# A change to a kernel

A Trainium2 kernel in raw Bass. Each change is traced through the code before it is run; then its result is given, and at the end why.

## The inputs

From the reference program:

~~~python
D_MODEL = 2048
BATCH = 1
SEQ = 128
DEPTH = 2
DEC_BATCH = 1
DEC_SEQ = 128
PAST_LEN = 128
GRID_W = 64
HEAD_DIM = 128
H_A = 6
H_B = 6
KV_B = 2
REP_B = H_B // KV_B
G_C = 4
C_GROUP = 128
W_A = H_A * HEAD_DIM
W_B = H_B * HEAD_DIM
W_C = G_C * C_GROUP
MIX_WIDTH = W_A + W_B + W_C
NA_ROWS = 8
NA_COLS = 16
WIN = 128
BLK = 128
CHUNK = 128
D_FF = -(-8 * D_MODEL // (3 * 256)) * 256
N_MOD = 6
ROPE_BASE = 10000.0
NORM_EPS = 1e-6
ATTN_SCALE = HEAD_DIM ** -0.5
Q_A = 0
K_A = Q_A + W_A
V_A = K_A + W_A
Q_B = V_A + W_A
K_B = Q_B + W_B
V_B = K_B + KV_B * HEAD_DIM
U_C = V_B + KV_B * HEAD_DIM
V_C = U_C + W_C
IN_WIDTH = V_C + W_C
kernel_name = 'hybrid_prefix_diffusion_step'
_drawn_inputs = setup_inputs
def setup_inputs(seed: int = 0) -> dict:
    key = jax.random.key(seed)
    ks = jax.random.split(key, 26)
    def nrm(k, shape, s):
        return jax.random.normal(k, shape, jnp.float32) * s
    D = D_MODEL
    return {
        'x_prompt': nrm(ks[0], (BATCH, SEQ, D), 1.0),
        'x_sample': nrm(ks[1], (DEC_BATCH, DEC_SEQ, D), 1.0),
        'cache_a_k': nrm(ks[2], (DEC_BATCH, DEPTH, H_A, PAST_LEN, HEAD_DIM), 1.0),
        'cache_a_v': nrm(ks[3], (DEC_BATCH, DEPTH, H_A, PAST_LEN, HEAD_DIM), 1.0),
        'cache_b_k': nrm(ks[4], (DEC_BATCH, DEPTH, KV_B, PAST_LEN, HEAD_DIM), 1.0),
        'cache_b_v': nrm(ks[5], (DEC_BATCH, DEPTH, KV_B, PAST_LEN, HEAD_DIM), 1.0),
        'c': nrm(ks[6], (DEC_BATCH, D), 1.0),
        'c_ctx': nrm(ks[7], (D,), 1.0),
        'mod_w': nrm(ks[8], (DEPTH, D, N_MOD * D), 0.5 * D ** -0.5),
        'mod_b': nrm(ks[9], (DEPTH, N_MOD * D), 0.02),
        'norm_mix_pre': 1.0 + nrm(ks[10], (DEPTH, D), 0.05),
        'norm_mix_post': 1.0 + nrm(ks[11], (DEPTH, D), 0.05),
        'norm_ffn_pre': 1.0 + nrm(ks[12], (DEPTH, D), 0.05),
        'norm_ffn_post': 1.0 + nrm(ks[13], (DEPTH, D), 0.05),
        'w_in': nrm(ks[14], (DEPTH, D, IN_WIDTH), D ** -0.5),
        'w_out': nrm(ks[15], (DEPTH, MIX_WIDTH, D), MIX_WIDTH ** -0.5),
        'rpb_a': nrm(ks[16], (DEPTH, H_A, 2 * NA_ROWS - 1, 2 * NA_COLS - 1), 0.3),
        'sink_b': nrm(ks[17], (DEPTH, KV_B, REP_B), 1.0),
        'gmlp_ln_g': 1.0 + nrm(ks[18], (DEPTH, W_C), 0.05),
        'gmlp_ln_b': nrm(ks[19], (DEPTH, W_C), 0.02),
        'gmlp_w': nrm(ks[20], (DEPTH, G_C, CHUNK, CHUNK), CHUNK ** -0.5),
        'gmlp_b': 1.0 + nrm(ks[21], (DEPTH, G_C, CHUNK), 0.1),
        'w_gate': nrm(ks[22], (DEPTH, D, D_FF), D ** -0.5),
        'w_up': nrm(ks[23], (DEPTH, D, D_FF), D ** -0.5),
        'w_down': nrm(ks[24], (DEPTH, D_FF, D), D_FF ** -0.5),
    }
def setup_inputs(seed=0):
    import zlib
    import numpy as np
    out = dict(_drawn_inputs(seed))
    spreads = {}
    factors = {'norm_mix_post': 2.707,
     'norm_ffn_post': 2.92,
     'rpb_a': 5.05,
     'sink_b': 8.0,
     'gmlp_ln_g': 4.256,
     'gmlp_ln_b': 8.0,
     'cache_b_k': 2.89}
    for name, (base, spread) in spreads.items():
        noise = np.random.default_rng([zlib.crc32(name.encode()), seed]).standard_normal(out[name].shape)
        drawn = base * np.exp(spread * noise) if base else spread * noise
        out[name] = __import__('jax').numpy.asarray(drawn.astype(out[name].dtype))
    for name, factor in factors.items():
        out[name] = (out[name] * factor).astype(out[name].dtype)
    return out
~~~

## The kernel

This version passes the check below. Parts that the changes do not touch are left out, as marked.

~~~python
from contextlib import ExitStack
import numpy as np
import concourse.bass as bass
from concourse import mybir
F32 = mybir.dt.float32
F32R = mybir.dt.float32r
ALU = mybir.AluOpType
ACT = mybir.ActivationFunctionType
AX_X = mybir.AxisListType.X
P = 128
D = 2048
KD = D // P
DEPTH = 2
CH = 512
ND = D // CH
NH = 6
KVB = 2
GC = 4
W_IN = 4608
W_INC = W_IN // CH
Q_A, K_A, V_A, Q_B, K_B, V_B, U_C, V_C = 0, 768, 1536, 2304, 3072, 3328, 3584, 4096
# ... lines 22 to 24 left out
NMODC = 6 * D // CH
# ... lines 26 to 28 left out
GRID = 64
KB = 2
# ... lines 31 to 45 stand in the diff
    s += [("soft", 1), ("value", 1), ("score", 3), ("gate_c", 0), ("gate_c", 1)]
    s += [("mod",)] * (n_mods > 2)
# ... lines 48 to 53 left out
class Plan:
    def __init__(self):
        self.unit, self.mod, self.use = 0, 0, dict.fromkeys(BANKS, 0)
        self.fills, self.fill = dict.fromkeys(BANKS, 0), {}
        self.at = {}
# ... lines 59 to 63 left out
        for l in range(DEPTH):
# ... lines 65 to 88 left out
            if l + 1 < DEPTH:
                self.mark((l, "mod_pre_mix"))
                self.mods(MOD_PRE_MIX)
# ... lines 92 to 98 stand in the diff
        for b in banks:
            self.use[b] += n
# ... lines 101 to 107 left out
    def turn(self):
# ... lines 109 to 116 left out
    def gate(self, l, which):
        self.at[(l, "gate_uses", which)] = [[self.take(f"X{s}") for s in range(2)] for _ in range(ND)]
# ... lines 119 to 125 stand in the diff
            elif step[0] == "score":
                banks = [self.acc() for _ in score_banks(step[1])]
            elif step[0] == "value":
                banks = [self.turn() for _ in range(2 if step[1] < 2 else 3)] + [self.acc() for _ in range(2)]
            elif step[0] == "gate_c":
                banks = [self.acc()]
# ... lines 132 to 135 left out
def build_program(nc, a):
    plan = Plan()
# ... lines 138 to 143 stand in the diff
        def sb(name, shape, dt=F32, at=ctx):
# ... lines 145 to 164 stand in the diff
        gatev = sb("gatev", [P, KD, 2])
        ssq = sb("ssq", [P, 2, ND])
# ... lines 167 to 177 left out
        sil = sb("sil", [P, 2, CH], F32, ffn)
        xtmp = sb("xtmp", [P, 2, 4, P], F32, ffn)
# ... lines 180 to 196 stand in the diff
        msum = sb("msum", [P, 2])
        clear = sb("clear", [P, len(BANKS)])
# ... lines 199 to 205 left out
        PADW = 2 * GRID - 1
        rpb_pad = nc.dram_tensor("rpb_pad", [DEPTH * NH * 3, PADW], F32, kind="Internal").ap()
        rpb_rows = nc.dram_tensor("rpb_rows", [GRID, DEPTH * NH * 3, PADW], F32, kind="Internal").ap()
# ... lines 209 to 214 stand in the diff
        const_loaded = sem("const_loaded")
        x_loaded = sem("x_loaded")
        pad_cleared = sem("pad_cleared")
        pad_filled = sem("pad_filled")
        pad_copied = sem("pad_copied")
        att_loaded = sem("att_loaded")
        vrows_clear = sem("vrows_clear")
        silu_ready = sem("silu_ready")
        cond_ready = sem("cond_ready")
# ... lines 224 to 226 left out
        mrow_ready = sem("mrow_ready")
# ... lines 228 to 238 left out
        rope_ready = sem("rope_ready")
# ... lines 240 to 244 left out
        vn_ready = sem("vn_ready")
# ... lines 246 to 253 left out
        def mod_t(l, v):
            c = (l * 6 + v) * KD * 2
# ... lines 256 to 263 stand in the diff
        N_ATT = 12
        block = ctx.enter_context(nc.Block())
        @block.sync
        def _(sp):
            def piece(u, ph, src):
                if not (isinstance(u, int) and u * UNIT + ph < RING):
                    sp.wait_ge(lo_ready, u * UNIT + (ph - RING + 1))
                sp.dma_start(raw[:, ph % RING], src.rearrange("(t p) n -> p t n", p=P)).then_inc(
                    raw_landed[ph % RING], 16)
# ... lines 273 to 310 stand in the diff
                            chunk(i + u, a["w_down"][l], c0 * CH, i * CH)
                    else:
                        for i in range(ND):
                            chunk(u, a["w_down"][l], c0 * CH, i * CH, 2 * n, 2 * n * i)
# ... lines 315 to 321 stand in the diff
        def _(pool):
            own = [0]
            def link(ins):
                own[0] += 1
                ins.then_inc(pool_own, 1)
                pool.wait_ge(pool_own, own[0])
            def load(dst, src, s):
                pool.dma_start(dst, src).then_inc(s, 16)
# ... lines 330 to 354 left out
            for l in range(DEPTH):
# ... lines 356 to 359 left out
                load(ck[:, NH:, :], a["cache_b_k"][0, l].rearrange("h k d -> k h d"), att_loaded)
# ... lines 361 to 368 stand in the diff
                        first = (l * NH * 3 + kr - qr + 1) * PADW + GRID - 1
                        src = bass.AP(rpb_rows.tensor, first,
                                      [[DEPTH * NH * 3 * PADW - 1, GRID], [3 * PADW, NH], [1, GRID]])
                        load(bias[qr * GRID:(qr + 1) * GRID, :, kr * GRID:(kr + 1) * GRID], src, att_loaded)
                _, _, use = plan.at[(l, "win")]
                for b in ("A0", "A1"):
# ... lines 375 to 381 stand in the diff
                for i in range(2):
                    for j in range(2):
                        ins = pool.tensor_tensor(c5[:, j::2, i, :], z5[:, j::2, 1 - i, :],
                                                 sn[:, j:j + 1, i, :].broadcast_to([P, 8, 32]), ALU.mult)
# ... lines 386 to 392 stand in the diff
                for s in range(2):
# ... lines 394 to 401 left out
        def _(pe):
            def free(b, i):
# ... lines 404 to 410 stand in the diff
                    pe.wait_ge(lo_ready, u * UNIT + (ph + j + 1))
                    slot = (ph + j) % RING
                    for kb in range(KB):
                        k = j * KB + kb
                        if ready:
                            ready(k)
                        for s in range(2):
                            t = slice(s * P, (s + 1) * P)
                            for n, (xs, ws_) in enumerate([(lo, whi), (hi, wlo), (hi, whi)]):
# ... lines 420 to 434 stand in the diff
                for t in range(4):
                    mm = pe.matmul(bank["T"][:, 2 * t:2 * t + 2], mrow[:, t * P:(t + 1) * P], rsel[:],
                                   start=True, stop=True)
                mm.then_inc(filled["T"], 1)
            def turn(b, i, tiles, skip_free=False):
                free(b, i)
                for n, t in enumerate(tiles):
                    mm = pe.transpose(bank[b][:, n * P:(n + 1) * P], t, ident[:])
# ... lines 443 to 448 left out
            def xt_ready_at(l, which):
                def ready(k):
                    if k % 4 == 0:
                        pe.wait_ge(xt_ready, xt_count(l, which) - 8 + 2 * (k // 4 + 1))
                return ready
            def gates(l, which):
                pe.wait_ge(gate_ready, 2 * l + which + 1)
                for n, uses in enumerate(plan.at[(l, "gate_uses", which)]):
                    for s, (bk, i) in enumerate(uses):
# ... lines 458 to 467 stand in the diff
                        if s == 1 and b == 3:
                            pe.wait_ge(rope_ready, l + 1)
# ... lines 470 to 514 left out
                    elif kind == "gate_c":
# ... lines 516 to 520 left out
                        for g in range(GC):
                            mm = pe.matmul(bank[b][:, g * P:(g + 1) * P], wst[:, g, :],
# ... lines 523 to 532 left out
            for t in range(4):
# ... lines 534 to 549 stand in the diff
                got = attention(l)
                gates(l, 0)
                u, _, use = plan.at[(l, "out")]
# ... lines 553 to 556 left out
                with pe.Fori(0, ND // 2) as i:
                    dense(i * 2 + u, "A", i + use["A0"], xt_hi, xt_lo)
# ... lines 559 to 587 stand in the diff
                    if g == 1:
# ... lines 589 to 593 left out
                    u, _, use2 = plan.at[(l, "down", g)]
# ... lines 595 to 598 left out
                    else:
                        for i in range(ND):
                            p = "AB"[i % 2]
                            dense(u, p, use2[p + "0"] + i // 2, ht_hi, ht_lo, nk=4 * n, ph=2 * n * i, ready=hidden_ready)
# ... lines 603 to 613 stand in the diff
        def _(act):
            n_sq = [0]
            n_hi = [0]
            def split(u, ph):
                if past_end(u, ph):
                    return
                act.wait_ge(raw_landed[ph % RING], u * (16 * UNIT // RING) + 16 * (ph // RING + 1))
                if not (isinstance(u, int) and u * UNIT + ph < RING):
                    act.wait_ge(w_used, u * UNIT + (ph - RING + 1))
                act.copy(whi[:, ph % RING], raw[:, ph % RING]).then_inc(hi_ready, 1)
            def fill_of(b, i):
                act.wait_ge(filled[b], plan.fill.get((b, i), i + 1) if isinstance(i, int) else i + 1)
            def square(src, dst):
# ... lines 627 to 629 left out
                act.activation(junk[:], src, ACT.Square, accum_out=dst).then_inc(sq_ready, 1)
# ... lines 631 to 644 stand in the diff
                    act.wait_ge(x_loaded, 32)
# ... lines 646 to 671 left out
            def attention(l):
                for s in range(2):
                    if s == 0:
                        _, _, use = plan.at[(l, "win")]
# ... lines 676 to 685 stand in the diff
                        j = step[-1] if kind != "turn_ws" else 0
                        if b == "X0":
                            fill_of(b, i)
                            act.copy(dst[:, 4 * j:4 * j + 4, :], four(bank[b][:])).then_inc(freed[b], 1)
# ... lines 690 to 718 left out
                    elif kind == "turn_c":
                        s = step[1]
                        b, i = banks[0]
                        fill_of(b, i)
                        high(xt_hi[:, 12:16, s * P:(s + 1) * P], four(bank[b][:]))
            def exp_last(n):
                act.activation(esink[:, n, 0:1], nmax[:, n, 0:1], ACT.Copy).then_inc(exp_ready, 1)
            for j in range(LEAD):
                split(0, j)
# ... lines 728 to 743 stand in the diff
                for i in range(ND):
                    ahead(split, u + i)
                    act.wait_ge(w_used, (u + i + 1) * UNIT)
# ... lines 747 to 749 left out
                    for s in range(2):
                        b = f"{'AB'[i % 2]}{s}"
                        act.wait_ge(freed[b], use[b] + i // 2 + 2)
# ... lines 753 to 763 stand in the diff
                            act.wait_ge(freed["B1"], i + (use["B1"] + 1))
                        for s in range(2):
                            act.activation(sil[:, s, :], bank[f"A{s}"][:], ACT.Silu).then_inc(freed[f"A{s}"], 1)
                    def hidden_high(i):
                        for s in range(2):
                            act.wait_ge(filled[f"X{s}"], i + (use[f"X{s}"] + 1))
                            act.wait_ge(x_loaded, 32)
                            act.copy(ht_hi[:, bass.ds(i * 4, 4), s * P:(s + 1) * P],
                                     four(bank[f"X{s}"][:])).then_inc(ht_hi_ready, 1)
# ... lines 773 to 787 stand in the diff
                    u, _, use2 = plan.at[(l, "down", g)]
                    for i in range(ND):
# ... lines 790 to 795 left out
                        for s in range(2):
# ... lines 797 to 799 left out
                            elif g == 2:
                                act.wait_ge(freed[b], use2[b] + i // 2 + 2)
                                square(f[:, s, i * CH:(i + 1) * CH], ssq[:, s, i:i + 1])
# ... lines 803 to 809 stand in the diff
            n_hi = [0]
            def link(ins):
                own[0] += 1
                ins.then_inc(dve_own, 1)
                dve.wait_ge(dve_own, own[0])
            def split(u, ph):
                if past_end(u, ph):
                    return
                dve.wait_ge(hi_ready, u * UNIT + (ph + 1))
                if not (isinstance(u, int) and u * UNIT + ph < RING):
                    dve.wait_ge(w_used, u * UNIT + (ph - RING + 1))
                dve.tensor_tensor(wlo[:, ph % RING], raw[:, ph % RING], whi[:, ph % RING].bitcast(F32),
# ... lines 822 to 830 stand in the diff
            def mean_square(sums, j):
# ... lines 832 to 875 left out
            def post(l, which):
# ... lines 877 to 880 left out
                for n in range(ND):
                    c = slice(n * CH, (n + 1) * CH)
                    for s in range(2):
                        ins = dve.scalar_tensor_tensor(out=f[:, s, c], in0=f[:, s, c], scalar=rstd[:, s:s + 1],
                                                       in1=gate[:, s, c], op0=ALU.mult, op1=ALU.mult)
                    link(ins)
                    for s in range(2):
                        dve.tensor_tensor(x[:, s, c], x[:, s, c], f[:, s, c], ALU.add).then_inc(x_new, 1)
            def attention(l):
# ... lines 890 to 899 stand in the diff
                        j = step[-1] if kind != "turn_ws" else 0
# ... lines 901 to 903 left out
                    elif kind == "score":
# ... lines 905 to 907 left out
                        for (b, i), heads in zip(banks, score_banks(n)):
                            fill_of(b, i)
                            k = len(heads)
                            sc = bank[b][:, 0:k * w].rearrange("p (h w) -> p h w", w=w)
# ... lines 912 to 954 left out
                    elif kind == "norm_v":
# ... lines 956 to 960 left out
                        dve.tensor_scalar(vmv[:, s, 1:2], vmv[:, s, 1:2], EPS, None, ALU.add).then_inc(vmv_ready, 1)
# ... lines 962 to 968 stand in the diff
                        fill_of(b, i)
                        for g in range(GC):
                            ug = z[:, s, U_C + g * P:U_C + (g + 1) * P]
                            c = 3 * P + 2 * KD + l * GC + g
                            ins = dve.scalar_tensor_tensor(out=ug, in0=bank[b][:, g * P:(g + 1) * P],
                                                           scalar=vcols[:, c:c + 1], in1=ug, op0=ALU.add, op1=ALU.mult)
                        ins.then_inc(freed[b], 1)
                    elif kind == "turn_c":
                        s = step[1]
# ... lines 978 to 1007 stand in the diff
                    mod_cols(i + m)
# ... lines 1009 to 1011 left out
                u, _, use = plan.at[(l, "out")]
                for i in range(ND):
                    ahead(split, u + i)
# ... lines 1015 to 1025 stand in the diff
                        for s in range(2):
                            dve.wait_ge(freed[f"A{s}"], i + (use[f"A{s}"] + 2))
                            dve.tensor_tensor(hid[:, s, :], sil[:, s, :], bank[f"B{s}"][:],
                                              ALU.mult).then_inc(freed[f"B{s}"], 1)
                    def hidden_low(i, first):
                        for s in range(2):
                            dve.wait_ge(ht_hi_ready, i * 2 + (first + s + 1))
                            t = (slice(None), bass.ds(i * 4, 4), slice(s * P, (s + 1) * P))
                            dve.tensor_tensor(ht_lo[t], four(bank[f"X{s}"][:]), ht_hi[t].bitcast(F32),
                                              ALU.subtract).then_inc(freed[f"X{s}"], 1)
# ... lines 1036 to 1053 stand in the diff
                    if g == 0:
                        gate_vector(l, 1)
                    if g == 1:
                        gates(l, 1)
                    u, _, use2 = plan.at[(l, "down", g)]
                    for i in range(ND):
# ... lines 1060 to 1065 left out
                        for s in range(2):
                            b = f"{'AB'[i % 2]}{s}"
                            if g:
                                c = slice(i * CH, (i + 1) * CH)
                                dve.tensor_tensor(f[:, s, c], f[:, s, c], bank[b][:], ALU.add).then_inc(freed[b], 1)
                post(l, 1)
# ... lines 1072 to 1078 stand in the diff
_OUTS = [(1, 128, 2048), (1, 128, 2048), (1, 2, 6, 128, 128), (1, 2, 6, 128, 128), (1, 2, 2, 128, 128), (1, 2, 2, 128, 128)]
def constants():
# ... lines 1081 to 1084 left out
    for axis, pos in enumerate((t // GRID, t % GRID)):
        ang = pos.astype(np.float32)[:, None] * freqs[None, :]
        rope[:, 0, axis, 0] = rope[:, 0, axis, 1] = np.cos(ang)
        rope[:, 1, axis, 0] = -np.sin(ang)
        rope[:, 1, axis, 1] = np.sin(ang)
# ... lines 1090 to 1097 stand in the diff
        "c_zero": np.zeros((DEPTH * NH * 3, 2 * GRID - 1), np.float32),
    }
# ... lines 1100 to 1113 left out
~~~

## The check

Each version is built for the chip and then run in the instruction-level simulator with its race detector on. The run must end, and the outputs must be finite and agree with the reference within bounds. A version can fail by a data race, a semaphore race, a deadlock, NaN or inf, wrong values, a read of memory that it has not written, or a refusal by the build. The simulator fills memory that was never written with NaN and refuses most reads of bytes that still belong to an earlier tile.

## Change 1, to the kernel above

~~~diff
--- before.py
+++ after.py
@@ -31,15 +31,17 @@
 UNIT = KD // KB
 RING = 4
 LEAD = 4
+IN_ONE = {1: range(0, 4), 5: range(4, 8)}
+IN_FIRST, IN_SECOND = {3: range(0, 4)}, {3: range(4, 8)}
 MOD_INIT = 8
-MOD_ATT = [4, 1]
-MOD_PRE_FFN = [3, 0]
+MOD_ATT = [3, 2]
+MOD_PRE_FFN = [4, 0]
 MOD_FFN = [True, False]
-MOD_PRE_MIX = 3
+MOD_PRE_MIX = 2
 BANKS = ["A0", "A1", "B0", "B1", "M", "X0", "X1", "T"]
 def attention_steps(n_mods):
-    s = [("turn", 0, b) for b in range(5)] + [("score", 0)] + [("turn_ws",)] + [("score", 1)]
-    s += [("turn_ck", b) for b in range(2)] + [("mod",)] * (n_mods > 0)
+    s = [("turn", 0, b) for b in range(5)] + [("score", 0), ("turn_ws",), ("turn_ck", 0), ("turn_ck", 1)]
+    s += [("score", 1)] + [("mod",)] * (n_mods > 0)
     s += [("norm_v", 0), ("norm_v", 1)]
     s += [("turn", 1, b) for b in range(5)] + [("soft", 0), ("value", 0), ("score", 2)]
     s += [("mod",)] * (n_mods > 1)
@@ -92,7 +94,6 @@
     def mark(self, key):
         self.at[key] = (self.unit, self.mod, dict(self.use))
     def mods(self, n):
-        self.unit += n
         self.mod += n
         self.takes(["M", "T"], n)
     def takes(self, banks, n):
@@ -119,7 +120,7 @@
     def attention(self, l):
         uses = []
         for step in attention_steps(MOD_ATT[l]):
-            mine = (self.unit, self.mod)
+            mine = self.mod
             banks = []
             if step[0] in ("turn", "turn_ck", "turn_ws", "turn_c"):
                 banks = [self.turn()]
@@ -138,6 +139,8 @@
     TOTAL = plan.unit * UNIT
     xin = [a["x_prompt"][0], a["x_sample"][0]]
     xout = [a["out_0"][0], a["out_1"][0]]
+    def four(ap):
+        return ap.rearrange("p (t c) -> p t c", t=4)
     with ExitStack() as ctx:
         def sem(name):
             return ctx.enter_context(nc.semaphore(name))
@@ -145,20 +148,20 @@
             return at.enter_context(nc.sbuf_tensor(name, shape, dt))
         bank = {b: ctx.enter_context(nc.psum_tensor(f"bank_{b}", [P, CH], F32)) for b in BANKS}
         raw = sb("raw", [P, RING, KB, CH])
+        mraw = sb("mraw", [P, RING, KB, CH])
         whi = sb("whi", [P, RING, KB, CH], F32R)
         wlo = sb("wlo", [P, RING, KB, CH], F32R)
         x = sb("x", [P, 2, D])
         xt_hi = sb("xt_hi", [P, KD, 2 * P], F32R)
         xt_lo = sb("xt_lo", [P, KD, 2 * P], F32R)
         ident = sb("ident", [P, P])
-        rsel = sb("rsel", [4, 2])
+        rsel = sb("rsel", [P, 2])
         rope = sb("rope", [P, 2, P])
         edge = sb("edge", [P, P])
-        vrows = sb("vrows", [P, 4, P])
         vcols = sb("vcols", [P, 4 * P])
         silu_c = sb("silu_c", [P, 2, KD])
-        cond = sb("cond", [P, KD * 4 + P], F32R)
-        mrow = sb("mrow", [4, CH])
+        cond = sb("cond", [P, KD * 2 + 32])
+        mrow = sb("mrow", [P, CH])
         modt = sb("modt", [P, DEPTH * NMODC * 8])
         shift = sb("shift", [P, KD, 2])
         scal = sb("scal", [P, KD, 2])
@@ -180,17 +183,17 @@
         ffn.close()
         z = sb("z", [P, 2, W_IN])
         qkt = sb("qkt", [P, 20, P])
-        ck = sb("ck", [P, NH + KVB, P])
         cv = sb("cv", [P, NH + KVB, P])
         ckt = sb("ckt", [P, NH + KVB, P])
         bias = sb("bias", [P, NH, P])
         turned_b = sb("turned_b", [P, 8, P])
-        crossed = sb("crossed", [P, 8, P])
         prob = sb("prob", [P, 2, NH, 2 * P])
         pt = sb("pt", [P, 12, P])
         ln_g = sb("ln_g", [P, CH])
-        ln_b = sb("ln_b", [P, CH])
-        ws = sb("ws", [P, GC, P])
+        vrows = four(z[:, 0, 0:4 * P])
+        late = prob[:, 1].rearrange("p h c -> p (h c)").rearrange("p (t c) -> p t c", c=P)
+        ck, ws = late[:, 0:8, :], late[:, 8:12, :]
+        crossed, ln_b = pt[:, 0:8, :], pt[:, 8:12, :].rearrange("p t c -> p (t c)")
         wst = sb("wst", [P, GC, P])
         sink = sb("sink", [P, NH])
         nsink = sb("nsink", [P, NH])
@@ -209,6 +212,8 @@
         filled = {b: sem(f"filled_{b}") for b in BANKS}
         freed = {b: sem(f"freed_{b}") for b in BANKS}
         raw_landed = [sem(f"raw_landed_{i}") for i in range(RING)]
+        mraw_landed = [sem(f"mraw_landed_{i}") for i in range(RING)]
+        mod_used = sem("mod_used")
         hi_ready = sem("hi_ready")
         lo_ready = sem("lo_ready")
         w_used = sem("w_used")
@@ -256,8 +261,6 @@
             return modt[:, c:c + KD * 2].rearrange("p (t c) -> p t c", c=2)
         def mod_done(l, v):
             return l * NMODC + (v + 1) * ND
-        def four(ap):
-            return ap.rearrange("p (t c) -> p t c", t=4)
         def xt_count(l, which):
             return 16 * l + 8 * (which + 1)
         N_CONST = 13
@@ -273,38 +276,47 @@
             def chunk(u, w, row0, col, pieces=UNIT, ph=0):
                 for j in range(pieces):
                     piece(u, ph + j, w[row0 + j * KB * P:row0 + (j + 1) * KB * P, bass.ds(col, CH)])
-            def mod_chunk(u, m, l):
-                chunk(u, a["mod_w"][l], 0, (m - l * NMODC) * CH)
-            u, m, _ = plan.at[("init",)]
-            mod_chunk(u, m, 0)
+            def mod_chunk(m, l, js=range(UNIT)):
+                for j in js:
+                    if not (isinstance(m, int) and m * UNIT + j < RING):
+                        sp.wait_ge(mod_used, m * UNIT + (j - RING + 1))
+                    src = a["mod_w"][l, j * KB * P:(j + 1) * KB * P, bass.ds((m - l * NMODC) * CH, CH)]
+                    sp.dma_start(mraw[:, j % RING], src.rearrange("(t p) n -> p t n", p=P)).then_inc(
+                        mraw_landed[j % RING], 16)
+            def both(u, w, col, m, l, behind):
+                for j in range(UNIT):
+                    piece(u, j, w[j * KB * P:(j + 1) * KB * P, bass.ds(col, CH)])
+                    if j in behind:
+                        mod_chunk(m, l, behind[j])
+            _, m, _ = plan.at[("init",)]
+            mod_chunk(m, 0)
             with sp.Fori(1, MOD_INIT) as i:
-                mod_chunk(i + u, i + m, 0)
+                mod_chunk(i + m, 0)
             for l in range(DEPTH):
                 u, m, _ = plan.at[(l, "win")]
-                with sp.Fori(0, W_INC) as i:
-                    mod_chunk(i * 2 + u, i + m, l)
-                    chunk(i * 2 + (u + 1), a["w_in"][l], 0, i * CH)
-                for step, _, (u, m) in plan.at[(l, "attention")]:
+                both(u, a["w_in"][l], 0, m, l, IN_ONE)
+                with sp.Fori(1, W_INC) as i:
+                    both(i + u, a["w_in"][l], i * CH, i + m, l, IN_ONE)
+                for step, _, m in plan.at[(l, "attention")]:
                     if step[0] == "mod":
-                        mod_chunk(u, m, l)
+                        mod_chunk(m, l)
                 u, _, _ = plan.at[(l, "out")]
                 with sp.Fori(0, ND) as i:
                     chunk(i + u, a["w_out"][l], 0, i * CH)
                 u, m, _ = plan.at[(l, "mod_pre_ffn")]
                 for i in range(MOD_PRE_FFN[l]):
-                    mod_chunk(u + i, m + i, l)
+                    mod_chunk(m + i, l)
                 for g, (c0, n) in enumerate(GROUPS):
                     u, m, _ = plan.at[(l, "up", g)]
-                    k = 3 if MOD_FFN[l] else 2
                     chunk(u, a["w_gate"][l], 0, c0 * CH)
                     with sp.Fori(0, n - 1) as i:
-                        chunk(i * k + (u + 1), a["w_up"][l], 0, i * CH + c0 * CH)
-                        chunk(i * k + (u + 2), a["w_gate"][l], 0, i * CH + (c0 + 1) * CH)
                         if MOD_FFN[l]:
-                            mod_chunk(i * k + (u + 3), i + m, l + 1)
-                    chunk(u + (n - 1) * k + 1, a["w_up"][l], 0, (c0 + n - 1) * CH)
-                    if MOD_FFN[l]:
-                        mod_chunk(u + n * k - 1, m + n - 1, l + 1)
+                            both(i * 2 + (u + 1), a["w_up"][l], i * CH + c0 * CH, i + m, l + 1, IN_FIRST)
+                            both(i * 2 + (u + 2), a["w_gate"][l], i * CH + (c0 + 1) * CH, i + m, l + 1, IN_SECOND)
+                        else:
+                            chunk(i * 2 + (u + 1), a["w_up"][l], 0, i * CH + c0 * CH)
+                            chunk(i * 2 + (u + 2), a["w_gate"][l], 0, i * CH + (c0 + 1) * CH)
+                    both(u + 2 * n - 1, a["w_up"][l], (c0 + n - 1) * CH, m + n - 1, l + 1, IN_ONE if MOD_FFN[l] else {})
                     u, _, _ = plan.at[(l, "down", g)]
                     if n == 4:
                         with sp.Fori(0, ND) as i:
@@ -315,7 +327,7 @@
                 if l + 1 < DEPTH:
                     u, m, _ = plan.at[(l, "mod_pre_mix")]
                     for i in range(MOD_PRE_MIX):
-                        mod_chunk(u + i, m + i, l + 1)
+                        mod_chunk(m + i, l + 1)
             sp.wait_ge(kv_stored, 16 * 4 * DEPTH)
             sp.wait_ge(x_stored, 32)
         @block.gpsimd
@@ -361,8 +373,8 @@
                 load(cv[:, 0:NH, :], a["cache_a_v"][0, l].rearrange("h k d -> k h d"), att_loaded)
                 load(cv[:, NH:, :], a["cache_b_v"][0, l].rearrange("h k d -> k h d"), att_loaded)
                 load(ln_g[:], a["gmlp_ln_g"][l:l + 1, :].broadcast_to([P, CH]), att_loaded)
-                load(ln_b[:], a["gmlp_ln_b"][l:l + 1, :].broadcast_to([P, CH]), att_loaded)
-                load(ws[:], a["gmlp_w"][l].rearrange("g p q -> p g q"), att_loaded)
+                load(ln_b, a["gmlp_ln_b"][l:l + 1, :].broadcast_to([P, CH]), att_loaded)
+                load(ws, a["gmlp_w"][l].rearrange("g p q -> p g q"), att_loaded)
                 load(sink[:], a["sink_b"][l:l + 1].rearrange("l g r -> l (g r)").broadcast_to([P, NH]), att_loaded)
                 for qr in range(2):
                     for kr in range(2):
@@ -375,7 +387,7 @@
                     pool.wait_ge(freed[b], use[b] + W_INC + 1)
                 zb = z[:, 1, Q_B:V_B].rearrange("p (h c) -> p h c", c=P)
                 z5 = z[:, 1, Q_B:V_B].rearrange("p (h i c) -> p h i c", i=2, c=32)
-                c5 = crossed[:].rearrange("p h c -> p (h c)").rearrange("p (h i c) -> p h i c", i=2, c=32)
+                c5 = crossed.rearrange("p h c -> p (h c)").rearrange("p (h i c) -> p h i c", i=2, c=32)
                 sn = rope[:, 1, :].rearrange("p (j i c) -> p j i c", j=2, i=2)
                 pool.wait_ge(const_loaded, 16 * N_CONST)
                 pool.tensor_tensor(turned_b[:], zb, rope[:, 0:1, :].broadcast_to([P, 8, P]), ALU.mult).then_inc(pool_own, 1)
@@ -386,7 +398,7 @@
                         ins.then_inc(pool_own, 1)
                 own[0] += 5
                 pool.wait_ge(pool_own, own[0])
-                pool.tensor_tensor(turned_b[:], turned_b[:], crossed[:], ALU.add).then_inc(rope_ready, 1)
+                pool.tensor_tensor(turned_b[:], turned_b[:], crossed, ALU.add).then_inc(rope_ready, 1)
                 for dst, col, n in ((a["out_2"], K_A, NH), (a["out_3"], V_A, NH), (a["out_4"], K_B, KVB), (a["out_5"], V_B, KVB)):
                     pool.dma_start(dst[0, l].rearrange("h t d -> t h d"),
                                    z[:, 0, col:col + n * P].rearrange("p (h c) -> p h c", c=P)).then_inc(kv_stored, 16)
@@ -404,7 +416,7 @@
                 pe.wait_ge(freed[b], i + 1)
             def read(b, i):
                 pe.wait_ge(freed[b], i + 2)
-            def dense(u, pair, i, hi, lo, nk=KD, ph=0, ready=None):
+            def dense(u, pair, i, hi, lo, nk=KD, ph=0, ready=None, m=None, behind={}):
                 free(pair + "0", i)
                 free(pair + "1", i)
                 for j in range(nk // KB):
@@ -420,15 +432,17 @@
                                 mm = pe.matmul(bank[f"{pair}{s}"][:], xs[:, k, t], ws_[:, slot, kb, :],
                                                start=(k == 0 and n == 0), stop=(k == nk - 1 and n == 2))
                     mm.then_inc(w_used, 1)
-            def mod(u):
-                for j in range(UNIT):
-                    pe.wait_ge(lo_ready, u * UNIT + (j + 1))
+                    if j in behind:
+                        mod(m, behind[j])
+            def mod(m, js=range(UNIT)):
+                for j in js:
+                    pe.wait_ge(mraw_landed[j % RING], m * (16 * UNIT // RING) + 16 * (j // RING + 1))
                     for kb in range(KB):
                         k = j * KB + kb
-                        st = cond[:, 4 * k:4 * k + P]
-                        pe.matmul(bank["M"][:], st, wlo[:, j % RING, kb, :], start=(k == 0), stop=False)
-                        mm = pe.matmul(bank["M"][:], st, whi[:, j % RING, kb, :], start=False, stop=(k == KD - 1))
-                    mm.then_inc(w_used, 1)
+                        g = 32 * (k % 4)
+                        mm = pe.matmul(bank["M"][g:g + 32, :], cond[:, 2 * k:2 * k + 32], mraw[:, j % RING, kb, :],
+                                       start=(k < 4), stop=(k >= KD - 4))
+                    mm.then_inc(mod_used, 1)
             def mod_tail(i):
                 pe.wait_ge(mrow_ready, i + 1)
                 free("T", i)
@@ -458,10 +472,10 @@
                         turn(bk, i, [gatev[:, 4 * n + t, s:s + 1].broadcast_to([P, P]) for t in range(4)])
             def attention(l):
                 got = {}
-                for step, banks, (u, m) in plan.at[(l, "attention")]:
+                for step, banks, m in plan.at[(l, "attention")]:
                     kind = step[0]
                     if kind == "mod":
-                        mod(u)
+                        mod(m)
                         mod_tail(m)
                     elif kind == "turn":
                         s, b = step[1:]
@@ -534,16 +548,15 @@
                 mm = pe.transpose(bank["X0"][:, t * P:(t + 1) * P], vrows[:, t, :], ident[:])
             mm.then_inc(filled["X0"], 1)
             pe.wait_ge(cond_ready, 1)
-            u, m, _ = plan.at[("init",)]
+            _, m, _ = plan.at[("init",)]
             with pe.Fori(0, MOD_INIT) as i:
-                mod(i + u)
+                mod(i + m)
                 mod_tail(i + m)
             for l in range(DEPTH):
                 pre(l, 0)
                 u, m, use = plan.at[(l, "win")]
                 with pe.Fori(0, W_INC) as i:
-                    mod(i * 2 + u)
-                    dense(i * 2 + (u + 1), "A", i + use["A0"], xt_hi, xt_lo, ready=xt_ready_at(l, 0))
+                    dense(i + u, "A", i + use["A0"], xt_hi, xt_lo, ready=xt_ready_at(l, 0), m=i + m, behind=IN_ONE)
                     mod_tail(i + m)
                 for b in ("A0", "A1"):
                     read(b, use[b] + W_INC - 1)
@@ -559,29 +572,25 @@
                     dense(i * 2 + (u + 1), "B", i + use["B0"], xt_hi, xt_lo)
                 u, m, _ = plan.at[(l, "mod_pre_ffn")]
                 for i in range(MOD_PRE_FFN[l]):
-                    mod(u + i)
+                    mod(m + i)
                     mod_tail(m + i)
                 pre(l, 1)
                 for g, (c0, n) in enumerate(GROUPS):
                     u, m, use = plan.at[(l, "up", g)]
-                    k = 3 if MOD_FFN[l] else 2
                     xr = xt_ready_at(l, 1)
                     def turn_hidden(i):
                         for s in range(2):
                             read(f"B{s}", i + use[f"B{s}"])
                             turn(f"X{s}", i + use[f"X{s}"], [hid[:, s, t * P:(t + 1) * P] for t in range(4)])
                     dense(u, "A", use["A0"], xt_hi, xt_lo, ready=xr)
+                    first, second, one = (IN_FIRST, IN_SECOND, IN_ONE) if MOD_FFN[l] else ({}, {}, {})
                     with pe.Fori(0, n - 1) as i:
-                        dense(i * k + (u + 1), "B", i + use["B0"], xt_hi, xt_lo)
-                        dense(i * k + (u + 2), "A", i + (use["A0"] + 1), xt_hi, xt_lo)
-                        if MOD_FFN[l]:
-                            mod(i * k + (u + 3))
+                        dense(i * 2 + (u + 1), "B", i + use["B0"], xt_hi, xt_lo, m=i + m, behind=first)
+                        dense(i * 2 + (u + 2), "A", i + (use["A0"] + 1), xt_hi, xt_lo, m=i + m, behind=second)
                         turn_hidden(i)
                         if MOD_FFN[l]:
                             mod_tail(i + m)
-                    dense(u + (n - 1) * k + 1, "B", use["B0"] + n - 1, xt_hi, xt_lo)
-                    if MOD_FFN[l]:
-                        mod(u + n * k - 1)
+                    dense(u + 2 * n - 1, "B", use["B0"] + n - 1, xt_hi, xt_lo, m=m + n - 1, behind=one)
                     turn_hidden(n - 1)
                     if MOD_FFN[l]:
                         mod_tail(m + n - 1)
@@ -603,11 +612,13 @@
                 if l + 1 < DEPTH:
                     u, m, _ = plan.at[(l, "mod_pre_mix")]
                     for i in range(MOD_PRE_MIX):
-                        mod(u + i)
+                        mod(m + i)
                         mod_tail(m + i)
-        def ahead(split, u, ph=0, pieces=UNIT):
+        def ahead(split, u, ph=0, pieces=UNIT, between=None):
             for j in range(pieces):
                 split(u, ph + LEAD + j)
+                if between and j == pieces - 2:
+                    between()
         def past_end(u, ph):
             return isinstance(u, int) and u * UNIT + ph >= TOTAL
         @block.scalar
@@ -631,14 +642,11 @@
             def high(dst, src):
                 n_hi[0] += 1
                 act.copy(dst, src).then_inc(hi_x, 1)
-            def mod_row(u, i):
-                act.wait_ge(w_used, u * UNIT + UNIT)
+            def mod_row(i):
+                act.wait_ge(mod_used, i * UNIT + UNIT)
                 if not (isinstance(i, int) and i == 0):
                     act.wait_ge(filled["T"], i)
-                act.copy(mrow[:], bank["M"][0:4, :]).then_inc(mrow_ready, 1)
-            def mod(u, i):
-                ahead(split, u)
-                mod_row(u, i)
+                act.copy(mrow[:], bank["M"][:]).then_inc(mrow_ready, 1)
             def pre(l, which):
                 j = 4 * l + 2 * which + 1
                 if which == 0 and l == 0:
@@ -676,10 +684,10 @@
                         for b in ("A0", "A1"):
                             act.wait_ge(freed[b], use[b] + W_INC + 1)
                     act.activation(z[:, s, U_C:W_IN], z[:, s, U_C:W_IN], ACT.Gelu_apprx_tanh).then_inc(gelu_ready, 1)
-                for step, banks, (u, m) in plan.at[(l, "attention")]:
+                for step, banks, m in plan.at[(l, "attention")]:
                     kind = step[0]
                     if kind == "mod":
-                        mod(u, m)
+                        mod_row(m)
                     elif kind in ("turn", "turn_ck", "turn_ws"):
                         b, i = banks[0]
                         dst = {"turn": qkt, "turn_ck": ckt, "turn_ws": wst}[kind]
@@ -728,16 +736,15 @@
             act.wait_ge(freed["X0"], 2)
             act.activation(silu_c[:].rearrange("p c t -> p (c t)"), vcols[:, 3 * P:3 * P + 2 * KD],
                            ACT.Silu).then_inc(silu_ready, 1)
-            u, m, _ = plan.at[("init",)]
-            mod(u, m)
+            _, m, _ = plan.at[("init",)]
+            mod_row(m)
             with act.Fori(1, MOD_INIT) as i:
-                mod(i + u, i + m)
+                mod_row(i + m)
             for l in range(DEPTH):
                 pre(l, 0)
                 u, m, _ = plan.at[(l, "win")]
                 with act.Fori(0, W_INC) as i:
-                    mod(i * 2 + u, i + m)
-                    ahead(split, i * 2 + (u + 1))
+                    ahead(split, i + u, between=lambda: mod_row(i + m))
                 attention(l)
                 gates(l, 0)
                 u, _, use = plan.at[(l, "out")]
@@ -753,11 +760,10 @@
                         square(f[:, s, i * CH:(i + 1) * CH], ssq[:, s, i:i + 1])
                 u, m, _ = plan.at[(l, "mod_pre_ffn")]
                 for i in range(MOD_PRE_FFN[l]):
-                    mod(u + i, m + i)
+                    mod_row(m + i)
                 pre(l, 1)
                 for g, (c0, n) in enumerate(GROUPS):
                     u, m, use = plan.at[(l, "up", g)]
-                    k = 3 if MOD_FFN[l] else 2
                     def silu(u, i, first=False):
                         act.wait_ge(w_used, u * UNIT + UNIT)
                         if not (first and g == 0 and l == 0):
@@ -773,15 +779,11 @@
                     ahead(split, u)
                     silu(u, 0, True)
                     with act.Fori(0, n - 1) as i:
-                        ahead(split, i * k + (u + 1))
-                        ahead(split, i * k + (u + 2))
-                        silu(i * k + (u + 2), i + 1)
-                        if MOD_FFN[l]:
-                            mod(i * k + (u + 3), i + m)
+                        ahead(split, i * 2 + (u + 1))
+                        ahead(split, i * 2 + (u + 2), between=(lambda: mod_row(i + m)) if MOD_FFN[l] else None)
+                        silu(i * 2 + (u + 2), i + 1)
                         hidden_high(i)
-                    ahead(split, u + (n - 1) * k + 1)
-                    if MOD_FFN[l]:
-                        mod(u + n * k - 1, m + n - 1)
+                    ahead(split, u + 2 * n - 1, between=(lambda: mod_row(m + n - 1)) if MOD_FFN[l] else None)
                     hidden_high(n - 1)
                     if g == 1:
                         gates(l, 1)
@@ -803,7 +805,7 @@
                 if l + 1 < DEPTH:
                     u, m, _ = plan.at[(l, "mod_pre_mix")]
                     for i in range(MOD_PRE_MIX):
-                        mod(u + i, m + i)
+                        mod_row(m + i)
         @block.vector
         def _(dve):
             own = [0]
@@ -822,9 +824,6 @@
                                   ALU.subtract).then_inc(lo_ready, 1)
             def fill_of(b, i):
                 dve.wait_ge(filled[b], plan.fill.get((b, i), i + 1) if isinstance(i, int) else i + 1)
-            def mod(u, i):
-                ahead(split, u)
-                mod_cols(i)
             def mod_cols(i):
                 dve.wait_ge(filled["T"], i + 1)
                 dve.tensor_scalar(modt[:, bass.ds(i * 8, 8)], bank["T"][:, 0:8], 1.0, None, ALU.mult).then_inc(freed["T"], 1)
@@ -890,10 +889,10 @@
                 dve.wait_ge(att_loaded, 16 * N_ATT * (l + 1))
                 dve.tensor_tensor(bias[:], bias[:], edge[:].unsqueeze(1).broadcast_to([P, NH, P]), ALU.add)
                 link(dve.tensor_scalar(nsink[:], sink[:], -1.0, None, ALU.mult))
-                for step, banks, (u, m) in plan.at[(l, "attention")]:
+                for step, banks, m in plan.at[(l, "attention")]:
                     kind = step[0]
                     if kind == "mod":
-                        mod(u, m)
+                        mod_cols(m)
                     elif kind in ("turn", "turn_ck", "turn_ws"):
                         b, i = banks[0]
                         dst = {"turn": qkt, "turn_ck": ckt, "turn_ws": wst}[kind]
@@ -962,7 +961,7 @@
                         dve.wait_ge(vrstd_ready, 2 * l + s + 1)
                         link(dve.tensor_scalar(v, v, vmv[:, s, 0:1], vrstd[:, s:s + 1], ALU.subtract, ALU.mult))
                         link(dve.tensor_tensor(v, v, ln_g[:], ALU.mult))
-                        dve.tensor_tensor(v, v, ln_b[:], ALU.add).then_inc(vn_ready, 1)
+                        dve.tensor_tensor(v, v, ln_b, ALU.add).then_inc(vn_ready, 1)
                     elif kind == "gate_c":
                         s = step[1]
                         b, i = banks[0]
@@ -978,30 +977,27 @@
                         b, i = banks[0]
                         t = (slice(None), slice(12, 16), slice(s * P, (s + 1) * P))
                         low(xt_lo[t], four(bank[b][:]), xt_hi[t], freed[b])
-            dve.memset(vrows[:], 0.0).then_inc(vrows_clear, 1)
+            dve.memset(vrows, 0.0).then_inc(vrows_clear, 1)
             dve.memset(minus_half[:], -0.5)
-            dve.memset(cond[:].bitcast(F32), 0.0)
+            dve.memset(cond[:, 2 * KD:], 0.0)
             for b in BANKS:
                 dve.memset(clear[:, BANKS.index(b):BANKS.index(b) + 1], 0.0).then_inc(freed[b], 1)
             fill_of("X0", 0)
             dve.tensor_copy(vcols[:], bank["X0"][:]).then_inc(freed["X0"], 1)
             dve.wait_ge(silu_ready, 1)
-            ct = cond[:, 0:4 * KD].rearrange("p (t j) -> p t j", j=4)
-            sc = silu_c[:].rearrange("p c t -> p t c")
-            link(dve.tensor_copy(ct[:, :, 0:2], sc))
-            dve.tensor_tensor(ct[:, :, 2:4], sc, ct[:, :, 0:2].bitcast(F32), ALU.subtract).then_inc(cond_ready, 1)
+            dve.tensor_copy(cond[:, 0:2 * KD].rearrange("p (t c) -> p t c", c=2),
+                            silu_c[:].rearrange("p c t -> p t c")).then_inc(cond_ready, 1)
             for j in range(LEAD):
                 split(0, j)
             u, m, _ = plan.at[("init",)]
             with dve.Fori(0, MOD_INIT) as i:
-                mod(i + u, i + m)
+                mod_cols(i + m)
             for l in range(DEPTH):
                 pre(l, 0)
                 u, m, use = plan.at[(l, "win")]
                 with dve.Fori(0, W_INC) as i:
-                    ahead(split, i * 2 + u)
-                    ahead(split, i * 2 + (u + 1))
-                    dve.wait_ge(w_used, i * (2 * UNIT) + (u + 2) * UNIT)
+                    ahead(split, i + u)
+                    dve.wait_ge(w_used, i * UNIT + (u + 1) * UNIT)
                     for s in range(2):
                         dve.tensor_scalar(z[:, s, bass.ds(i * CH, CH)], bank[f"A{s}"][:], 1.0, None,
                                           ALU.mult).then_inc(freed[f"A{s}"], 1)
@@ -1015,11 +1011,10 @@
                 post(l, 0)
                 u, m, _ = plan.at[(l, "mod_pre_ffn")]
                 for i in range(MOD_PRE_FFN[l]):
-                    mod(u + i, m + i)
+                    mod_cols(m + i)
                 pre(l, 1)
                 for g, (c0, n) in enumerate(GROUPS):
                     u, m, use = plan.at[(l, "up", g)]
-                    k = 3 if MOD_FFN[l] else 2
                     def multiply(u, i):
                         dve.wait_ge(w_used, u * UNIT + UNIT)
                         dve.wait_ge(filled["X1"], i + use["X1"])
@@ -1036,18 +1031,14 @@
                     first = 2 * (FFC * l + c0)
                     ahead(split, u)
                     with dve.Fori(0, n - 1) as i:
-                        ahead(split, i * k + (u + 1))
-                        multiply(i * k + (u + 1), i)
-                        ahead(split, i * k + (u + 2))
-                        if MOD_FFN[l]:
-                            ahead(split, i * k + (u + 3))
+                        ahead(split, i * 2 + (u + 1))
+                        multiply(i * 2 + (u + 1), i)
+                        ahead(split, i * 2 + (u + 2))
                         hidden_low(i, first)
                         if MOD_FFN[l]:
                             mod_cols(i + m)
-                    ahead(split, u + (n - 1) * k + 1)
-                    multiply(u + (n - 1) * k + 1, n - 1)
-                    if MOD_FFN[l]:
-                        ahead(split, u + n * k - 1)
+                    ahead(split, u + 2 * n - 1)
+                    multiply(u + 2 * n - 1, n - 1)
                     hidden_low(n - 1, first)
                     if MOD_FFN[l]:
                         mod_cols(m + n - 1)
@@ -1072,7 +1063,7 @@
                 if l + 1 < DEPTH:
                     u, m, _ = plan.at[(l, "mod_pre_mix")]
                     for i in range(MOD_PRE_MIX):
-                        mod(u + i, m + i)
+                        mod_cols(m + i)
 _INS = ['x_prompt', 'x_sample', 'cache_a_k', 'cache_a_v', 'cache_b_k', 'cache_b_v', 'c', 'c_ctx', 'mod_w', 'mod_b',
         'norm_mix_pre', 'norm_mix_post', 'norm_ffn_pre', 'norm_ffn_post', 'w_in', 'w_out', 'rpb_a', 'sink_b',
         'gmlp_ln_g', 'gmlp_ln_b', 'gmlp_w', 'gmlp_b', 'w_gate', 'w_up', 'w_down']
@@ -1090,8 +1081,8 @@
     col = t % GRID
     c0 = np.clip(col - 8, 0, GRID - 16)
     ok = (col[None, :] >= c0[:, None]) & (col[None, :] < c0[:, None] + 16)
-    rsel = np.zeros((4, 2), np.float32)
-    rsel[[0, 2], 0] = rsel[[1, 3], 1] = 1
+    rsel = np.zeros((P, 2), np.float32)
+    rsel[0::32, 0] = rsel[1::32, 1] = 1
     return {
         "c_ident": np.eye(P, dtype=np.float32), "c_rsel": rsel, "c_rope": rope.reshape(P, 2 * P),
         "c_edge": np.where(ok, 0, NEG).astype(np.float32),
~~~

### Trace

1. The hunks, in order.
- Constants: `IN_ONE`, `IN_FIRST`, `IN_SECOND`; new mod counts; `turn_ck` moved before `score 1`.
- `Plan.mods` no longer advances `unit`; `mine` is the mod index alone.
- `four` is defined earlier. New `mraw` (16 KiB per partition); `rsel` and `mrow` get 128 rows; `cond` becomes fp32 [P, 64].
- `vrows` is a view of `z`; `ck` and `ws` are views of `prob[:, 1]`; `crossed` and `ln_b` are views of `pt`.
- New semaphores `mraw_landed[0..3]` and `mod_used`.
- SP: mod pieces go into `mraw`, interleaved with weights by `both`.
- Pool: view names only.
- PE: `mod` reads `mraw` in fp32 into four 32-row groups of bank M; `dense` takes `behind`.
- ACT: `mod_row` waits on `mod_used`; `ahead` takes `between`.
- DVE: `mod_cols` alone; the `cond` build is one copy; unit numbers shrink.
- Host: `rsel` selects rows 0, 32, 64, 96 and 1, 33, 65, 97.

2. Mod counts. Before, one layer's attention and pre-FFN mods were 4+3 and 1+0; now they are 3+4 and 2+0, and pre-mix falls from 3 to 2. Layer 0: 8 init + 9 win + 3 + 4 = 24, all of layer 0's NMODC. Layer 1: 11 in layer 0's FFN (groups of 4, 4, 3, taking D_FF/512 = 11) + 2 pre-mix + 9 win + 2 = 24. The counts close.

3. Space. Gone: vrows 2048, ck 4096, crossed 4096, ln_b 2048, ws 2048, and 512 of `cond`, 14848 bytes. Added: 16384. The growth is 1536 bytes. Printed persistent tiles: 65536 (raw, mraw, whi, wlo) + 16384 (x) + 32768 (xt) + 8488 (small ones) = 123176. Attention tiles: z 36864, qkt 10240, cv 4096, ckt 4096, bias 3072, turned_b 4096, prob 12288, pt 6144, ln_g 2048, wst 2048, in all 84992. The sum is 208168 against about 208 KiB, leaving 4824 for tiles declared in left-out lines. The full total cannot be formed; nothing printed exceeds the limit.

4. Is the new mod matmul legal and right? `cond[:, 2 * k:2 * k + 32]` ends at column 62 for k = 15, inside 64. The output `bank["M"][g:g + 32, :]` starts at partition 0, 32, 64 or 96 and spans 512 fp32, one bank. `start=(k < 4)` fires once per row group. The Trainium skill's PSUM page says that a first matmul clears the written bits over the bank and only the quadrants it writes, so the four groups do not disturb each other. Rows g and g+1 hold the two conditions' partial sums; other rows hold finite products that `rsel` weighs with 0. Every row of M is written before ACT copies it. This closes.

5. Do the new views collide? `ck` and `ws` are read by PE transposes in `turn_ck` and `turn_ws`, now issued before `score 1`. Whatever DVE writes after the fill of `score 1` follows those transposes, because matmuls complete in program order (the skill's TensorE page). `ln_b` is read in `norm_v`, before `soft 0` on DVE. `crossed` is last read by the addition that increments `rope_ready`, and PE waits for that at turn (1, 3), before `value 0`. The exact `prob` and `pt` writes, and Pool's wait before the loads, are in left-out lines. No fault shows here.

6. `vrows` in `z`: DVE passes `fill_of("X0", 0)` only after the PE transposes read it, and ACT passes `freed["X0"] >= 2` before silu. The aliasing closes for those engines' printed later work.

7. Ring arithmetic of `mraw`. Piece q = 8m + j waits `mod_used >= q - 3`, so piece q - 4, the last user of its slot, is consumed. PE waits m*32 + 16*(j//4 + 1): m=0, j=0 gives 16; m=0, j=4 gives 32; m=1, j=0 gives 48. Each slot has one DMA in flight. The counts match.

8. Start-up order: who lets the first mod chunk go past four pieces? SP begins with `mod_chunk(m, 0)`, m = 0. Pieces j = 0..3 are issued without a wait. At j = 4, `m * UNIT + j < RING` is 4 < 4, false, so SP executes `sp.wait_ge(mod_used, 1)`. Up to here SP has issued nothing into `raw`; only `piece` increments `raw_landed`, and its first call is in layer 0's `both`, after all 64 init mod pieces.

9. `mod_used` is incremented only in PE's `mod`, which for init follows `pe.wait_ge(cond_ready, 1)`. `cond_ready` is incremented by DVE's `tensor_copy` into `cond`, after `dve.wait_ge(silu_ready, 1)`. `silu_ready` is incremented by ACT's `ACT.Silu` on `vcols`.

10. Does ACT reach that silu? In front of it stands `for j in range(LEAD): split(0, j)`. `split(0, 0)`: `past_end(0, 0)` is false, then `act.wait_ge(raw_landed[0], 0 * 32 + 16)`. Before the change, unit 0 was the first mod chunk and SP loaded its first four pieces into `raw` at once, so this passed. Now unit 0 is the first `w_in` chunk, since `mods` no longer advances `unit`. `raw_landed[0]` stays 0.

11. The cycle is: ACT waits `raw_landed[0] >= 16` from SP; SP waits `mod_used >= 1` from PE; PE waits `cond_ready >= 1` from DVE; DVE waits `silu_ready >= 1` from ACT. Could Pool or a left-out line break it? Pool's DMAs increment none of these four semaphores, and the silu is behind the split in ACT's own stream. All four waits and their sole printed increments are in view. No data timing changes this.

12. A second instance of the same kind. In the last win trip (i = 8), ACT's `ahead` reaches j = 4, which is piece 0 of `w_out`, before `between` at j == 6. SP issues `w_out` only after layer 0's three attention mod chunks. The first of them, at piece 4, needs PE to use its piece 0. PE is held at `mod_tail` on `mrow_ready`, which ACT gives only in `between`. That would hang as well, were the start passed.

13. Middle win trips, checked for contrast: splits up to 8u+10 need SP's next-unit pieces 0..2 and mods 0..3. Mod 3 needs all eight mods of the current chunk, and PE runs the last four of those after dense piece 5, whose split is already done. Those trips progress.

14. Weighing. The start-up cycle of step 11 is met first and holds on every schedule; the end-of-win cycle comes later. The unseen part of the space total is the only rival, and the growth is small. The forecast is a deadlock before the first mod matmul.

Verdict before the run: it deadlocks (chance of passing: 3 in 100).

### Result

The version deadlocked.

~~~text
DeadlockException: Deadlock detected!
simulate(): machine quiescent with 18 timeline(s) still parked — deadlock:
  core 0 I-12567: parked on SemWait { wait: SyncWait { sync_type: semaphore, id: 135, ant_name: Some("silu_ready"), wait_mode: sem_ge_imm, wait_value: Some(1), wait_reg: None }, receive_overhead_ns: 7 }
  core 0 I-2524: parked on SemWait { wait: SyncWait { sync_type: semaphore, id: 144, ant_name: Some("ms_ready"), wait_mode: sem_ge_imm, wait_value: Some(1), wait_reg: None }, receive_overhead_ns: 35 }
  core 0 I-2615: parked on SemWait { wait: SyncWait { sync_type: semaphore, id: 136, ant_name: Some("cond_ready"), wait_mode: sem_ge_imm, wait_value: Some(1), wait_reg: None }, receive_overhead_ns: 12 }
  core 0 I-57: parked on SemWait { wait: SyncWait { sync_type: semaphore, id: 124, ant_name: Some("mod_used"), wait_mode: sem_ge_imm, wait_value: Some(1), wait_reg: None }, receive_overhead_ns: 0 }
  core 0 I-9846: parked on SemWait { wait: SyncWait { sync_type: semaphore, id: 116, ant_name: Some("raw_landed_0"), wait_mode: sem_ge_imm, wait_value: Some(16), wait_reg: None }, receive_overhead_ns: 8 }
[cut]
~~~

## Trying a fix

Steps 8 to 12 found it: `raw_landed_0` at 16, `mod_used` at 1, `cond_ready` and `silu_ready` at 1 are step 11's four waits; the message is cut later. With ACT's and DVE's splits left where they are, a repair must issue the `LEAD` weight pieces before mods, also before `mod_pre_ffn` and `mod_pre_mix`, where ACT's `ahead` precedes `mod_row`.

~~~diff
--- before.py
+++ after.py
@@ -284,9 +284,11 @@
                     sp.dma_start(mraw[:, j % RING], src.rearrange("(t p) n -> p t n", p=P)).then_inc(
                         mraw_landed[j % RING], 16)
-            def both(u, w, col, m, l, behind):
+            def both(u, w, col, m, l, behind, issued=0):
                 for j in range(UNIT):
-                    piece(u, j, w[j * KB * P:(j + 1) * KB * P, bass.ds(col, CH)])
+                    if j >= issued:
+                        piece(u, j, w[j * KB * P:(j + 1) * KB * P, bass.ds(col, CH)])
                     if j in behind:
                         mod_chunk(m, l, behind[j])
+            chunk(plan.at[(0, "win")][0], a["w_in"][0], 0, 0, LEAD)
             _, m, _ = plan.at[("init",)]
             mod_chunk(m, 0)
@@ -295,19 +297,22 @@
             for l in range(DEPTH):
                 u, m, _ = plan.at[(l, "win")]
-                both(u, a["w_in"][l], 0, m, l, IN_ONE)
+                both(u, a["w_in"][l], 0, m, l, IN_ONE, LEAD)
                 with sp.Fori(1, W_INC) as i:
                     both(i + u, a["w_in"][l], i * CH, i + m, l, IN_ONE)
+                u, _, _ = plan.at[(l, "out")]
+                chunk(u, a["w_out"][l], 0, 0, LEAD)
                 for step, _, m in plan.at[(l, "attention")]:
                     if step[0] == "mod":
                         mod_chunk(m, l)
-                u, _, _ = plan.at[(l, "out")]
-                with sp.Fori(0, ND) as i:
+                chunk(u, a["w_out"][l], LEAD * KB * P, 0, UNIT - LEAD, LEAD)
+                with sp.Fori(1, ND) as i:
                     chunk(i + u, a["w_out"][l], 0, i * CH)
-                u, m, _ = plan.at[(l, "mod_pre_ffn")]
-                for i in range(MOD_PRE_FFN[l]):
-                    mod_chunk(m + i, l)
                 for g, (c0, n) in enumerate(GROUPS):
                     u, m, _ = plan.at[(l, "up", g)]
-                    chunk(u, a["w_gate"][l], 0, c0 * CH)
+                    chunk(u, a["w_gate"][l], 0, c0 * CH, LEAD)
+                    if g == 0:
+                        for i in range(MOD_PRE_FFN[l]):
+                            mod_chunk(plan.at[(l, "mod_pre_ffn")][1] + i, l)
+                    chunk(u, a["w_gate"][l], LEAD * KB * P, c0 * CH, UNIT - LEAD, LEAD)
                     with sp.Fori(0, n - 1) as i:
                         if MOD_FFN[l]:
@@ -327,4 +332,5 @@
                 if l + 1 < DEPTH:
                     u, m, _ = plan.at[(l, "mod_pre_mix")]
+                    chunk(plan.at[(l + 1, "win")][0], a["w_in"][l + 1], 0, 0, LEAD)
                     for i in range(MOD_PRE_MIX):
                         mod_chunk(m + i, l + 1)
~~~

At each of the four places SP now issues the `LEAD` pieces that ACT and DVE split ahead, before any wait on `mod_used`. Their `lo_ready` waits need only earlier pieces, so no new cycle closes. Piece numbers and landing counts stay the same, and no space is added. The remaining risk is a fault that the hang hid, chiefly the tiles now viewed inside `prob`, `pt` and `z`, whose writers stand partly in left-out lines. Chance of passing: 77 in 100.

The patched version passed the check.

The run confirms that the reported cycle is gone and that the patched version passes in the simulator; it was not run on a chip. The patch cures the fault by matching SP's load order to the splits. It gives up loading the mod chunks before the next phase's first `LEAD` weight pieces, at start-up and at three kinds of phase boundary. The try's "must issue the `LEAD` weight pieces before mods" is stricter than the fault needs: at start-up, with the splits left where they are, they need only come before SP's first wait on `mod_used`, at mod piece 4. No run tested each of the four moved loads alone.

## Why change 1 failed

The rule comes from the code: each engine's stream waits in program order, so a load that one engine needs next may not be queued behind a load whose buffer is freed only after that engine moves on. Before the change, mod and weight chunks shared one ring and one unit numbering, so the splits looked ahead in the same order in which SP loaded. A chip would hang too.

The trace in hindsight. The forecast was right, by the true cause; steps 8 to 11 decided it.

Step 3 is false in "leaving 4824 for tiles declared in left-out lines": the printed `msum` (8), `clear` (32), `sink` (24) and `nsink` (24) are not in the sum, so about 4,600 remain. The build produced a program, which settles the space doubt.

Step 12's second cycle is sound by the code, but no run showed it; the patched version lacks it, since the first `LEAD` pieces of `w_out` now precede the attention mods. Step 12 stops at that boundary; the mods before the FFN of layer 0 and before layer 1's win loop had the same order.

Step 5 left the `prob` and `pt` writes and Pool's wait to left-out lines; the passing run shows no fault in those views.

To carry over. When one shared load ring is split into two that one queue still feeds in order, recheck every lookahead consumer at start-up and at each phase boundary: what it waits for must be issued before any load whose buffer is freed only after that consumer moves on.
